# A change to a kernel

A Trainium2 kernel in raw Bass. Each change is traced through the code before it is run; then its result is given, and at the end why.

## The inputs

From the reference program:

~~~python
D_MODEL = 1024
BATCH = 1
SEQ = 512
DEPTH = 2
DEC_BATCH = 1
DEC_SEQ = 64
PAST_LEN = 128
CHUNK = 64
LEFT_CHUNKS = 8
BAND_PAST = LEFT_CHUNKS * CHUNK
BAND = BAND_PAST + CHUNK
N_HEADS = 16
HEAD_DIM = D_MODEL // N_HEADS
REL_CLIP = 128
N_REL = 2 * REL_CLIP + 1
CONV_WIDTH = 31
CONV_STATE = CONV_WIDTH - 1
N_GROUPS = 4
EXPERTS_PER_GROUP = 8
N_EXPERTS = N_GROUPS * EXPERTS_PER_GROUP
TOP_K_IN_GROUP = 2
D_EXPERT = D_MODEL // 4
N_MIXERS = 2
N_ATTN_LAYERS = (DEPTH + 1) // 2
N_CONV_LAYERS = DEPTH // 2
RMS_EPS = 1e-6
LN_EPS = 1e-5
KV_KEEP = min(BAND_PAST, PAST_LEN)
kernel_name = 'streaming_chunkattn_conformerconv_hmoe'
_drawn_inputs = setup_inputs
def setup_inputs(seed: int = 0) -> dict:
    key = jax.random.key(seed)
    ks = jax.random.split(key, 26)
    f32 = jnp.float32
    D = D_MODEL
    A, C, L = N_ATTN_LAYERS, N_CONV_LAYERS, DEPTH
    def nrm(k, shape, scale):
        return jax.random.normal(k, shape, f32) * scale
    return {
        'x_prompt': nrm(ks[0], (BATCH, SEQ, D), 1.0),
        'x_sample': nrm(ks[1], (DEC_BATCH, DEC_SEQ, D), 1.0),
        'cache_attn_k': nrm(ks[2], (A, DEC_BATCH, KV_KEEP, N_HEADS, HEAD_DIM), 1.0),
        'cache_attn_v': nrm(ks[3], (A, DEC_BATCH, KV_KEEP, N_HEADS, HEAD_DIM), 1.0),
        'cache_conv': nrm(ks[4], (C, DEC_BATCH, CONV_STATE, D), 0.5),
        'norm_mix': 1.0 + nrm(ks[5], (L, D), 0.05),
        'norm_ffn': 1.0 + nrm(ks[6], (L, D), 0.05),
        'norm_final': 1.0 + nrm(ks[7], (D,), 0.05),
        'w_qkv': nrm(ks[8], (A, D, 3 * D), D ** -0.5),
        'w_o': nrm(ks[9], (A, D, D), D ** -0.5),
        'rel_table': nrm(ks[10], (A, N_HEADS, N_REL), 0.5),
        'w_pw1': nrm(ks[11], (C, D, 2 * D), D ** -0.5),
        'b_pw1': nrm(ks[12], (C, 2 * D), 0.02),
        'w_dw': nrm(ks[13], (C, CONV_WIDTH, D), CONV_WIDTH ** -0.5),
        'b_dw': nrm(ks[14], (C, D), 0.02),
        'ln_g': 1.0 + nrm(ks[15], (C, D), 0.05),
        'ln_b': nrm(ks[16], (C, D), 0.02),
        'w_pw2': nrm(ks[17], (C, D, D), D ** -0.5),
        'b_pw2': nrm(ks[18], (C, D), 0.02),
        'w_group': nrm(ks[19], (L, D, N_GROUPS), D ** -0.5),
        'b_group': nrm(ks[20], (L, N_GROUPS), 0.01),
        'w_router': nrm(ks[21], (L, D, N_EXPERTS), D ** -0.5),
        'b_router': nrm(ks[22], (L, N_EXPERTS), 0.01),
        'w_gate': nrm(ks[23], (L, N_EXPERTS, D, D_EXPERT), D ** -0.5),
        'w_up': nrm(ks[24], (L, N_EXPERTS, D, D_EXPERT), D ** -0.5),
        'w_down': nrm(ks[25], (L, N_EXPERTS, D_EXPERT, D), D_EXPERT ** -0.5),
    }
def setup_inputs(seed=0):
    import zlib
    import numpy as np
    out = dict(_drawn_inputs(seed))
    spreads = {}
    factors = {'ln_b': 2.939}
    for name, (base, spread) in spreads.items():
        noise = np.random.default_rng([zlib.crc32(name.encode()), seed]).standard_normal(out[name].shape)
        drawn = base * np.exp(spread * noise) if base else spread * noise
        out[name] = __import__('jax').numpy.asarray(drawn.astype(out[name].dtype))
    for name, factor in factors.items():
        out[name] = (out[name] * factor).astype(out[name].dtype)
    return out
~~~

## The kernel

This version passes the check below. Parts that the changes do not touch are left out, as marked.

~~~python
from contextlib import ExitStack
import concourse.bass as bass
from concourse import mybir
F32 = mybir.dt.float32
I32 = mybir.dt.int32
ALU = mybir.AluOpType
ACT = mybir.ActivationFunctionType
AX = mybir.AxisListType
P = 128
TAPS_HALF = 64
BIG = 3.0e38
class Steps:
    def __init__(self, engine, sem):
        self.engine, self.sem, self.base, self.count = engine, sem, 0, 0
    def done(self, instruction):
        instruction.then_inc(self.sem, 1)
        self.count += 1
        self.engine.wait_ge(self.sem, self.base + self.count)
    def enter(self, turn, per_turn):
        self.base, self.start = turn * per_turn + self.count, self.count
        self.count = 0
    def leave(self, turns, per_turn):
        assert self.count == per_turn, self.count
        self.base, self.count = 0, self.start + turns * per_turn
def encoder(nc, x_prompt, x_sample, cache_attn_k, cache_attn_v, cache_conv,
# ... lines 26 to 29 left out
    SEQ, D = x_prompt.shape[1:]
    DEC = x_sample.shape[1]
    TOKENS = SEQ + DEC
    TILES = SEQ // P + 1
    rows = [P] * (TILES - 1) + [DEC]
    C = D // P
    KEEP, HEADS, HD = cache_attn_k.shape[2:]
    PAIRS = HEADS // 2
    NREL = rel_rev.shape[2]
    CHUNK = TAPS_HALF
    TAPS = w_dw.shape[1]
    STATE = TAPS - 1
    GROUPS = w_group.shape[2]
    EXPERTS = w_router.shape[2]
    PER_GROUP = EXPERTS // GROUPS
    FE = w_gate.shape[3]
    FC = FE // P
    LAYERS = w_gate.shape[0]
    HALF = D // 2
    CAP = P // 2
    EPAIRS = EXPERTS // 2
    MAXQ = (TOKENS - 1) // CAP
    OVER = 2 * ((2 * TOKENS // CAP + 1) // 2)
    OPAIRS = OVER // 2
    RC = GROUPS + EXPERTS
    assert HD == CHUNK == DEC and HEADS * HD == D and KEEP == P and C == 8 and FC == 2
    SCALE = float(HD) ** -0.5
    KCOLS = SEQ + KEEP + DEC
    WIN = 2 * P
    EXT = P - 1 + WIN
    SPAN = STATE + SEQ + STATE + DEC
    OUTS = SPAN - STATE
    UNITS = 2 * TILES
    with ExitStack() as ctx:
        def sb(name, shape, dt=F32):
            return ctx.enter_context(nc.sbuf_tensor(name, shape, dt))
        def sem(name):
            return ctx.enter_context(nc.semaphore(name))
        bank = [ctx.enter_context(nc.psum_tensor(f"bank{i}", [P, 512], F32)) for i in range(8)]
        bias_rows = nc.dram_tensor("bias_rows", [P, HEADS, EXT], F32).ap()
        SLOTS = (EXPERTS + OVER) * CAP
        x_sorted = nc.dram_tensor("x_sorted", [SLOTS, D], F32).ap()
        y_sorted = nc.dram_tensor("y_sorted", [SLOTS, D], F32).ap()
        x = sb("x", [P, TILES, D])
        xn_flat = sb("xn_flat", [P, TILES * D])
# ... lines 75 to 77 left out
        gain = sb("gain", [P, 2, D])
        ident = sb("ident", [P, P])
# ... lines 80 to 90 left out
        tok = sb("tok", [P, 24, TILES])
        down_iota = sb("down_iota", [P, EXPERTS])
        up_iota = sb("up_iota", [P, EXPERTS])
        qrow = sb("qrow", [P, MAXQ])
        qcmp = sb("qcmp", [P, TILES, EXPERTS])
        ecnt = sb("ecnt", [P, 6, EXPERTS])
# ... lines 97 to 102 stand in the diff
        up_i = sb("up_i", [P, OVER + EXPERTS], I32)
        slot = sb("slot", [P, 2, TILES], I32)
        gate_w = sb("gate_w", [P, 2, TILES])
        soft = sb("soft", [P, 3, 5])
        xn = xn_flat[:].rearrange("p (j d) -> p j d", j=TILES)
        xn_cp = xn_flat[:].rearrange("p (j c q) -> p j q c", j=TILES, c=C)
        xt = xt_flat[:, 0:C * TOKENS].rearrange("p (c t) -> p c t", c=C)
        yg = xt_flat[:].rearrange("p (j d) -> p j d", j=TILES)
        def cut(flat, sizes):
            out, at = [], 0
            for n in sizes:
                out.append(flat[:, at:at + n])
                at += n
            assert at <= flat.shape[1], (at, flat.shape)
            return out
        W3 = 3 * C * P
        part = cut(ring[:, 0, :], [W3, W3] + [2 * TOKENS, KCOLS, (TILES + 1) * P] * 2)
# ... lines 120 to 123 left out
        part = cut(ring[:, 1, :], [HEADS * WIN, C * D])
        bias_flat = part[0]
        bias = part[0].rearrange("p (h m) -> p h m", h=HEADS)
        wo_sb = part[1].rearrange("p (c n) -> p c n", c=C)
        part = cut(work[:], [5 * SEQ, 2 * SEQ, 2 * 2 * P, 2 * P, EXT + 1])
# ... lines 129 to 136 left out
        part = cut(work[:], [D, D, D, D, FE, FE, FE, D])
        xe = part[0:2]
        xte = [a.rearrange("p (c r) -> p c r", c=C) for a in part[2:4]]
        sg, hid, hts = part[4], part[5], part[6].rearrange("p (c r) -> p c r", c=FC)
        hid_cp = hid.rearrange("p (c q) -> p q c", c=FC)
        ysb = [part[7], gain[:, 1, :]]
        part = cut(work[:], [2 * C * P, 2 * C * P, SPAN, SPAN, TOKENS])
        wp = [part[s].rearrange("p (w c n) -> p w c n", w=2, c=C) for s in range(2)]
        u = part[2:4]
        sig = part[4]
        dw_flat = xn_flat[:, 0:C * TOKENS]
        dw = dw_flat.rearrange("p (c t) -> p c t", c=C)
# ... lines 149 to 161 stand in the diff
        ident0 = sem("ident0")
        rel_in = sem("rel_in"); rel_ext = sem("rel_ext"); rel_out = sem("rel_out"); bias_in = sem("bias_in")
        bias_masked = sem("bias_masked"); zeros_in = sem("zeros_in"); wo_in = sem("wo_in")
        squares = sem("squares"); meansq = sem("meansq"); rooted = sem("rooted"); normed = sem("normed")
        turned = sem("turned"); turn_ev_a = sem("turn_ev_a"); turn_ev_d = sem("turn_ev_d")
        dve_steps = sem("dve_steps"); act_steps = sem("act_steps"); pool_steps = sem("pool_steps")
        wa_in = [sem(f"wa_in{s}") for s in range(2)]; vc_in = [sem(f"vc_in{s}") for s in range(2)]
        q_mm = sem("q_mm"); k_mm = sem("k_mm"); small_mm = sem("small_mm"); v_mm = sem("v_mm"); v4_mm = sem("v4_mm")
        q_ev = sem("q_ev"); k_ev = sem("k_ev"); small_ev = sem("small_ev"); v_ev = sem("v_ev"); v4_ev = sem("v4_ev")
        score_mm = sem("score_mm"); score_free = sem("score_free"); maxed = sem("maxed"); exped = sem("exped")
        probs = sem("probs"); pt_mm = sem("pt_mm"); pt_ev = sem("pt_ev"); os_mm = sem("os_mm"); os_ev = sem("os_ev")
        op_mm = sem("op_mm"); op_ev = sem("op_ev"); krow_mm = sem("krow_mm"); krow_ev = sem("krow_ev")
        kv_out = [sem(f"kv_out{s}") for s in range(2)]
        proj_mm = sem("proj_mm"); proj_ev = sem("proj_ev")
        route_mm = sem("route_mm"); gates_max = sem("gates_max"); gates_exp = sem("gates_exp")
        second = sem("second"); second_exp = sem("second_exp"); picks = sem("picks"); ranks = sem("ranks")
        routed = sem("routed"); scattered = sem("scattered"); gathered = [sem(f"gathered{j}") for j in range(TILES)]
        combined = sem("combined")
        class ExpertSems:
            def __init__(self, tag, slots=2):
                two = lambda n: [sem(f"{tag}_{n}{s}") for s in range(slots)]
                self.y_free = sem(f"{tag}_y_free") if slots == 1 else None
                self.x_in, self.gu_in, self.dn_in, self.y_out = two("x_in"), two("gu_in"), two("dn_in"), two("y_out")
                (self.xt_mm, self.xt_ev_a, self.xt_ev_d, self.gu_mm, self.silu, self.hid, self.ht_mm, self.ht_ev,
                 self.dn_mm, self.y_ev_a, self.y_ev_d) = (
                    sem(f"{tag}_{n}") for n in ("xt_mm", "xt_ev_a", "xt_ev_d", "gu_mm", "silu", "hid", "ht_mm", "ht_ev",
                                                "dn_mm", "y_ev_a", "y_ev_d"))
        base = ExpertSems("ex")
        extras = [ExpertSems(f"ov{l}", 1) for l in range(LAYERS)]
        extra_end = sem("extra_end")
# ... lines 192 to 198 stand in the diff
        y_ready = sem("y_ready"); out_done = sem("out_done")
        dyn = bass.ds
        FREE = 1
        def norm_act(act, steps, n):
            for j in range(TILES):
                r = rows[j]
# ... lines 205 to 210 left out
        def norm_dve(dve, steps, n):
            dve.wait_ge(squares, TILES * (n + 1))
            nc.vector.tensor_scalar(ss[:, 1, :], ss[:, 0, :], 1.0 / D, 1e-6, ALU.mult, ALU.add).then_inc(meansq, 1)
# ... lines 214 to 217 left out
            for j in range(TILES):
# ... lines 219 to 223 left out
                nc.vector.scalar_tensor_tensor(out, src, ss[0:r, 2, j:j + 1], g, ALU.mult, ALU.mult).then_inc(normed, 1)
        def turn_pe(pe, n):
            for j in range(TILES):
                r = rows[j]
                pe.wait_ge(normed, TILES * n + j + 1)
                at = TILES * n + j
                if at >= 2:
                    pe.wait_ge(turn_ev_a, at - 1)
                    pe.wait_ge(turn_ev_d, at - 1)
# ... lines 233 to 237 left out
        def turn_copy(eng, copy, n, j, half, done):
            r, at = rows[j], TILES * n + j
# ... lines 240 to 261 left out
        def project_pe(pe, n, act_t, w):
            for j in range(TILES):
                for h in range(2):
                    at = 2 * TILES * n + 2 * j + h
# ... lines 266 to 272 left out
        def project_dve(dve, steps, n, bias_row):
            for j in range(TILES):
                for h in range(2):
                    at = 2 * TILES * n + 2 * j + h
# ... lines 277 to 408 left out
        def attn_act(act, steps):
            def query_copy(n, s):
                act.wait_ge(q_mm, n + 1)
                for h in range(2):
                    hd = slice(h * HD, (h + 1) * HD)
                    ins = nc.scalar.activation(qz[s][hd, h, 0:SEQ], bank[0][hd, :], ACT.Copy, scale=SCALE)
# ... lines 415 to 469 left out
        def attn_dve(dve, steps):
# ... lines 471 to 481 left out
            def add_bias(n, uu):
# ... lines 483 to 495 left out
                nc.vector.tensor_tensor(prob[0:q, b, far:nk], src[0:q, far:nk],
                                        bias_flat[0:q, dyn(hh * WIN + b0, near)], ALU.add).then_inc(score_free, 1)
# ... lines 498 to 500 left out
            def normalise(n, uu):
# ... lines 502 to 505 left out
                nc.vector.tensor_scalar(prob[0:q, b, 0:nk], prob[0:q, b, 0:nk], soft[0:q, 2, b:b + 1], None,
                                        ALU.mult).then_inc(probs, 1)
            def sample_copy(n):
                dve.wait_ge(os_mm, n + 1)
                nc.vector.tensor_copy(xn_flat[:, dyn(n * TOKENS + SEQ, DEC)], bank[2][:, 0:DEC]).then_inc(os_ev, 1)
            def prompt_copy(n):
                dve.wait_ge(op_mm, n + 1)
                nc.vector.tensor_copy(xn_flat[:, dyn(n * TOKENS, SEQ)], bank[7][:]).then_inc(op_ev, 1)
            def pair(n, s, k, more):
# ... lines 515 to 517 left out
                for uu in range(UNITS):
                    normalise(n, uu)
                    if uu + 2 < UNITS:
                        add_bias(n, uu + 2)
                    if uu == 3:
                        sample_copy(n)
                        if more:
                            key_copy(n + 1, s2)
                    if uu == 9 and more:
                        value_copy(n + 1, s2, k2)
# ... lines 528 to 534 stand in the diff
            dve.wait_ge(bias_masked, 1)
            key_copy(0, 0)
            value_copy(0, 0, 0)
            value4_copy(0, 0, 0)
            PER = 2 * UNITS
            with dve.Fori(0, PAIRS // 2 - 1) as it:
                steps.enter(it, PER)
# ... lines 542 to 548 left out
        def heads2d(a):
            return a.rearrange("t h d -> t (h d)")
        def attn_sync(sp):
            wq = w_qkv[0].rearrange("(p c) n -> p c n", c=C)
            def load(n, s):
                for w in range(3):
                    sp.dma_start(wa[s][:, w, :, :], wq[:, :, dyn(w * D + n * P, P)]).then_inc(wa_in[s], 16)
# ... lines 556 to 575 stand in the diff
                    sp.wait_ge(v4_mm, n + 1)
# ... lines 577 to 582 stand in the diff
                pool.wait_ge(v_ev, n + 1)
                pool.wait_ge(v4_ev, n + 1)
                for src, dst in ((k_rows[:, s, 0, :], kp_out[0, 0]), (vv[s][:, TILES - 2, :], vp_out[0, 0])):
# ... lines 586 to 594 stand in the diff
            pe.wait_ge(small_in, 64 * (l + 1))
            for j in range(TILES):
                for c in range(C):
                    mm = nc.tensor.matmul(bank[4][0:rows[j], j * RC:(j + 1) * RC], xt_tile(c, j), router_w[:, c, :],
                                          start=c == 0, stop=c == C - 1)
            mm.then_inc(route_mm, 1)
# ... lines 601 to 615 left out
        def router_dve(dve, steps, l):
# ... lines 617 to 648 left out
            V.tensor_tensor(picked[:], hot[:, 0, :, :], hot[:, 1, :, :], ALU.add).then_inc(picks, 1)
# ... lines 650 to 659 left out
            for q in range(MAXQ):
                do(V.tensor_scalar(ecnt[:, 2, :], ecnt[:, 0, :], float(CAP * (q + 1)), None, ALU.is_gt))
                do(V.tensor_tensor(ecnt[:, 1, :], ecnt[:, 1, :], ecnt[:, 2, :], ALU.add))
            do(V.memset(ecnt[:, 3, :], 0.0))
            do(V.tensor_tensor_scan(ecnt[:, 4, :], ecnt[:, 1, :], ecnt[:, 3, :], 0.0, ALU.add, ALU.add))
            do(V.tensor_tensor(ecnt[:, 5, :], ecnt[:, 4, :], ecnt[:, 1, :], ALU.subtract))
            do(V.tensor_tensor(ocmp[:], orow[:].unsqueeze(2).to_broadcast([P, OVER, EXPERTS]),
# ... lines 667 to 673 stand in the diff
                                 (8, over_tiles(up_iota[:])), (9, over_tiles(ecnt[:, 5, :]))):
                    do(V.tensor_tensor(qcmp[:], h, col, ALU.mult))
                    do(V.tensor_reduce(tok[:, out, :], qcmp[:], AX.X, ALU.add))
                do(V.memset(tok[:, 10, :], 0.0))
                for q in range(MAXQ):
                    do(V.tensor_scalar(tok[:, 11, :], tok[:, 7, :], float(CAP * (q + 1)), None, ALU.is_ge))
# ... lines 680 to 684 left out
                do(V.tensor_tensor(tok[:, 12, :], tok[:, 12, :], tok[:, 13, :], ALU.mult))
                do(V.tensor_tensor(tok[:, 12, :], tok[:, 12, :], tok[:, 8, :], ALU.add))
                do(V.tensor_tensor(tok[:, 12, :], tok[:, 12, :], tok[:, 10, :], ALU.subtract))
                do(V.scalar_tensor_tensor(tok[:, 14, :], tok[:, 12, :], float(CAP), tok[:, 7, :], ALU.mult, ALU.add))
                V.tensor_copy(slot[:, k, :], tok[:, 14, :]).then_inc(routed, 1)
        def scatter_pool(pool, l):
# ... lines 691 to 697 stand in the diff
                                            xn[0:rows[j], j, :], None, bounds_check=SLOTS - 1,
                                            oob_is_err=True).then_inc(scattered, 16)
        def gather_pool(pool, l):
            for s in range(2):
                pool.wait_ge(base.y_out[s], 16 * (EPAIRS // 2) * (l + 1) + 16)
            pool.wait_ge(extra_end, l + 1)
            pool.wait_ge(scattered, 16 * 2 * TILES * (l + 1))
            for j in range(TILES):
                for k in range(2):
                    dst = (xn, yg)[k]
                    pool.indirect_dma_start(dst[0:rows[j], j, :], None, y_sorted,
                                            bass.IndirectOffsetOnAxis(slot[0:rows[j], k, j:j + 1], 0),
                                            bounds_check=SLOTS - 1, oob_is_err=True).then_inc(gathered[j], 16)
        def combine_dve(dve, steps, l):
            for j in range(TILES):
# ... lines 713 to 716 left out
                nc.vector.scalar_tensor_tensor(x[0:r, j, :], yg[0:r, j, :], gate_w[0:r, 1, j:j + 1],
                                               x[0:r, j, :], ALU.mult, ALU.add).then_inc(combined, 1)
        def ex_turn_pe(pe, m, i, s, k):
            pe.wait_ge(m.x_in[s], 16 * (k + 1))
            pe.wait_ge(m.xt_ev_a, i + FREE)
            pe.wait_ge(m.xt_ev_d, i + FREE)
# ... lines 723 to 725 left out
        def ex_up_pe(pe, m, i, s, k, loads):
            pe.wait_ge(m.xt_ev_a, i + 1 + FREE)
            pe.wait_ge(m.xt_ev_d, i + 1 + FREE)
# ... lines 729 to 735 left out
        def ex_down_pe(pe, m, i, s, k, loads):
# ... lines 737 to 743 left out
            pe.wait_ge(m.y_ev_d, i + FREE)
# ... lines 745 to 751 left out
        def ex_turn_copy(eng, copy, m, i, s, half, done):
            eng.wait_ge(m.xt_mm, i + 1)
            copy(xte[s][:, 4 * half:4 * half + 4, :], bank[half][:].rearrange("p (c r) -> p c r", c=4)).then_inc(done, 1)
        def ex_silu_act(act, m, i, s):
            act.wait_ge(m.gu_mm, i + 1)
            act.wait_ge(m.hid, i + FREE)
            nc.scalar.activation(sg, bank[2 + s][:, 0:FE], ACT.Silu).then_inc(m.silu, 1)
        def ex_hid_dve(dve, m, i, s):
            dve.wait_ge(m.silu, i + 1)
            nc.vector.tensor_tensor(hid_cp, sg.rearrange("p (q c) -> p q c", c=FC),
                                    bank[2 + s][:, FE:2 * FE].rearrange("p (q c) -> p q c", c=FC), ALU.mult).then_inc(m.hid, 1)
# ... lines 763 to 765 left out
        def ex_y_copy(eng, copy, m, i, s, k, half, done):
            eng.wait_ge(m.dn_mm, i + 1)
            if m is base:
                eng.wait_ge(m.y_out[s], 16 * k + 16)
            else:
                eng.wait_ge(m.y_free, i + FREE)
            copy(ysb[s][:, half * HALF:(half + 1) * HALF], bank[5 + half][:]).then_inc(done, 1)
        def rows_of(a, i):
            return a[dyn(i * P, P), :]
        def turns(eng, body, l, steps=None):
            first = EPAIRS * l
            with eng.Fori(0, EPAIRS // 2 - 1) as it:
                for s in range(2):
                    body(first + 2 * it + s, s, first // 2 + it, 2 * it + s, True)
# ... lines 780 to 788 stand in the diff
            def body(i, s, k, local, more):
                ex_up_pe(pe, base, i, s, k, 2)
                if more:
                    ex_turn_pe(pe, base, i + 1, (s + 1) % 2, k + (s + 1) // 2)
                ex_down_pe(pe, base, i, s, k, 1)
            turns(pe, body, l)
            extra = extras[l]
            def further(i):
                ex_turn_pe(pe, extra, i, 0, i)
                ex_up_pe(pe, extra, i, 0, i, 4)
                ex_down_pe(pe, extra, i, 0, i, 2)
            extra_turns(pe, l, further)
        def experts_act(act, l):
            ex_turn_copy(act, nc.scalar.copy, base, EPAIRS * l, 0, 0, base.xt_ev_a)
            def body(i, s, k, local, more):
                ex_silu_act(act, base, i, s)
                if more:
                    ex_turn_copy(act, nc.scalar.copy, base, i + 1, (s + 1) % 2, 0, base.xt_ev_a)
                ex_y_copy(act, nc.scalar.copy, base, i, s, k, 0, base.y_ev_a)
            turns(act, body, l)
            extra = extras[l]
            def further(i):
                ex_turn_copy(act, nc.scalar.copy, extra, i, 0, 0, extra.xt_ev_a)
                ex_silu_act(act, extra, i, 0)
                ex_y_copy(act, nc.scalar.copy, extra, i, 0, i, 0, extra.y_ev_a)
            extra_turns(act, l, further)
        def experts_dve(dve, l):
            ex_turn_copy(dve, nc.vector.tensor_copy, base, EPAIRS * l, 0, 1, base.xt_ev_d)
            def body(i, s, k, local, more):
                ex_hid_dve(dve, base, i, s)
                if more:
                    ex_turn_copy(dve, nc.vector.tensor_copy, base, i + 1, (s + 1) % 2, 1, base.xt_ev_d)
                ex_ht_dve(dve, base, i)
                ex_y_copy(dve, nc.vector.tensor_copy, base, i, s, k, 1, base.y_ev_d)
            turns(dve, body, l)
            extra = extras[l]
            def further(i):
                ex_turn_copy(dve, nc.vector.tensor_copy, extra, i, 0, 1, extra.xt_ev_d)
                ex_hid_dve(dve, extra, i, 0)
                ex_ht_dve(dve, extra, i)
                ex_y_copy(dve, nc.vector.tensor_copy, extra, i, 0, i, 1, extra.y_ev_d)
            extra_turns(dve, l, further)
        def gu_load(sp, l, p, s):
            for w, src in enumerate((w_gate, w_up)):
                sp.dma_start(wgu[s][:, w, :, :, :].rearrange("p e c f -> p e (c f)"),
                             src[l, dyn(2 * p, 2)].rearrange("e (p c) f -> p e (c f)", c=C)).then_inc(base.gu_in[s], 16)
        def dn_load(sp, l, p, s):
            sp.dma_start(wdn[s].rearrange("p e c n -> p e (c n)"),
                         w_down[l, dyn(2 * p, 2)].rearrange("e (p c) n -> p e (c n)", c=FC)).then_inc(base.dn_in[s], 16)
        def first_loads(sp, l, s):
            if s == 0 and l == 0:
                sp.wait_ge(op_ev, PAIRS + FREE)
                for b in range(2):
                    sp.wait_ge(kv_out[b], 64 * PAIRS // 2 + 16)
# ... lines 843 to 846 left out
        def experts_sync(sp, l):
            sp.wait_ge(scattered, 16 * 2 * TILES * (l + 1))
            for s in range(2):
                sp.dma_start(xe[s], rows_of(x_sorted, s)).then_inc(base.x_in[s], 16)
            def body(i, s, k, local, more):
                if local is not None and not isinstance(local, int):
                    sp.wait_ge(base.xt_mm, i + 1)
                    sp.dma_start(xe[s], rows_of(x_sorted, local + 2)).then_inc(base.x_in[s], 16)
                    sp.wait_ge(base.gu_mm, i + 1)
                    gu_load(sp, l, local + 2, s)
                    sp.wait_ge(base.dn_mm, i + 1)
                    dn_load(sp, l, local + 2, s)
# ... lines 859 to 869 stand in the diff
                    for w, src in enumerate((w_gate, w_up)):
                        sp.dma_start(wgu[0][:, w, e, :, :].rearrange("p c f -> p (c f)"),
# ... lines 872 to 884 stand in the diff
            def load(cc, s):
                for w in range(2):
                    sp.dma_start(wp[s][:, w, :, :], wp1[:, :, dyn(w * D + cc * P, P)]).then_inc(wp_in[s], 16)
            for s in range(2):
                load(s, s)
            sp.dma_start(w2, w_pw2[0].rearrange("(c p) n -> p c n", p=P)).then_inc(w2_in, 16)
            sp.dma_start(raw[0:TAPS, :], w_dw[0]).then_inc(raw_in, 16)
            for n, row in enumerate((b_dw[0], ln_g[0], ln_b[0], b_pw1[0, 0:D], b_pw1[0, D:2 * D])):
                sp.dma_start(raw[TAPS + n:TAPS + n + 1, :], row.rearrange("(a n) -> a n", a=1)).then_inc(raw_in, 16)
            first_loads(sp, 1, 0)
            with sp.Fori(0, C // 2 - 1) as it:
                for s in range(2):
                    sp.wait_ge(glu_mm, 2 * it + s + 1)
                    load(2 * it + s + 2, s)
        def conv_small_pe(pe):
# ... lines 900 to 903 left out
            pe.wait_ge(x_in, 48)
            for c in range(C):
                mm = nc.tensor.transpose(bank[6][:, c * STATE:(c + 1) * STATE], conv_cache[0:STATE, c * P:(c + 1) * P],
                                         ident[0:STATE, 0:STATE])
            mm.then_inc(raw_mm, 1)
        def conv_pe(pe):
# ... lines 910 to 929 stand in the diff
            mm.then_inc(last_mm, 1)
            pe.wait_ge(conv_done, C + CONV_LEAD)
            for c in range(C):
                nc.tensor.matmul(bank[5][:], mean_w[:], dw[:, c, 0:SEQ], start=c == 0, stop=c == C - 1)
            for c in range(C):
                mm = nc.tensor.matmul(bank[6][:, 0:DEC], mean_w[:], dw[:, c, SEQ:TOKENS], start=c == 0, stop=c == C - 1)
# ... lines 936 to 946 left out
        def conv_act(act, steps):
            act.wait_ge(raw_mm, 1)
            nc.scalar.copy(chan, bank[5][:, 0:C * NV].rearrange("p (c v) -> p c v", c=C)).then_inc(raw_ev, 1)
            act.wait_ge(raw_mm, 2)
            nc.scalar.copy(state, bank[6][:, 0:C * STATE].rearrange("p (c k) -> p c k", c=C)).then_inc(raw_ev, 1)
            act.wait_ge(raw_ev, 2)
            def fill(n, s):
                act.wait_ge(conv_done, n - 1 + CONV_LEAD)
                nc.scalar.copy(cvec[s], chan_flat[:, dyn(n * NV, NV)])
                nc.scalar.copy(u[s][:, STATE + SEQ:2 * STATE + SEQ],
                               state_flat[:, dyn(n * STATE, STATE)]).then_inc(u_filled, 1)
# ... lines 958 to 969 stand in the diff
                for s in range(2):
                    chunk(2 * it + s, s)
            act.wait_ge(last_mm, 1)
            for h in range(2):
                ins = nc.scalar.copy(last_rows[0:2 * STATE, h * HALF:(h + 1) * HALF], bank[h][0:2 * STATE, :])
            ins.then_inc(last_ev, 1)
# ... lines 976 to 978 left out
            nc.scalar.activation(sig[:], sig[:], ACT.Sqrt).then_inc(std_done, 1)
            act.wait_ge(scaled, 1)
            for c in range(C):
                nc.scalar.activation(dw[:, c, :], dw[:, c, :], ACT.Silu, bias=chan[:, c, TAPS + 2:TAPS + 3],
                                     scale=chan[:, c, TAPS + 1:TAPS + 2]).then_inc(swished, 1)
        CONV_LEAD = 2
        conv_cache = sb("conv_cache", [STATE, D])
        last_rows = raw
# ... lines 987 to 1019 stand in the diff
                            bank[6][:, 0:DEC].unsqueeze(1).to_broadcast([P, C, DEC]), ALU.subtract).then_inc(centred, 1)
            dve.wait_ge(var_mm, 1)
            V.tensor_scalar(sig[:, 0:SEQ], bank[5][:], 1e-5, None, ALU.add)
            V.tensor_scalar(sig[:, SEQ:TOKENS], bank[6][:, 0:DEC], 1e-5, None, ALU.add).then_inc(var_ev, 1)
            dve.wait_ge(std_done, 1)
            steps.done(V.reciprocal(sig[:], sig[:]))
            V.tensor_tensor(dw, dw, sig[:].unsqueeze(1).to_broadcast([P, C, TOKENS]), ALU.mult).then_inc(scaled, 1)
            dve.wait_ge(gain_in, 16 * B_PW2_LOAD)
            project_dve(dve, steps, 1, gain[:, 0, :])
        CONSTS = 5
        block = ctx.enter_context(nc.Block())
        @block.sync
        def _(sp):
            xp = x_prompt[0].rearrange("(j p) d -> p j d", p=P)
            sp.dma_start(x[:, 0:TILES - 1, :], xp).then_inc(x_in, 16)
            sp.dma_start(x[0:DEC, TILES - 1, :], x_sample[0]).then_inc(x_in, 16)
            sp.dma_start(gain[:, 0, :], broadcast(norm_mix[0])).then_inc(gain_in, 16)
            attn_sync(sp)
            sp.dma_start(conv_cache[:], cache_conv[0, 0]).then_inc(x_in, 16)
            for l in range(LAYERS):
                sp.wait_ge(normed, TILES * (2 * l + 1))
                if l == 1:
                    sp.dma_start(gain[:, 0, :], broadcast(b_pw2[0])).then_inc(gain_in, 16)
                    conv_sync(sp)
                    sp.wait_ge(last_ev, 1)
                    sp.dma_start(cp_out[0, 0], last_rows[0:STATE, :]).then_inc(out_done, 16)
                    sp.dma_start(cs_out[0, 0], last_rows[STATE:2 * STATE, :]).then_inc(out_done, 16)
                    sp.wait_ge(proj_ev, 2 * TILES * 2)
                    sp.wait_ge(out_done, 32)
                sp.dma_start(gain[:, 0, :], broadcast(norm_ffn[l])).then_inc(gain_in, 16)
# ... lines 1050 to 1057 left out
                sp.dma_start(gain[:, 0, :], broadcast(norm_mix[l + 1] if l + 1 < LAYERS else norm_final)).then_inc(gain_in, 16)
# ... lines 1059 to 1064 left out
        def _(pool):
            steps = Steps(pool, pool_steps)
            for t, fill, cmp, pat, mult, b in ((ident, 1.0, ALU.not_equal, [[-1, P]], 1, 0),):
                steps.done(pool.memset(t[:], 0.0))
                pool.affine_select(out=t[:], in_=t[:], compare_op=cmp, fill=fill, base=b, pattern=pat,
                                   channel_multiplier=mult).then_inc(ident0, 1)
# ... lines 1071 to 1079 left out
            steps.done(pool.memset(ss[:], 1.0))
            steps.done(pool.iota(down_i[:], [[-1, EXPERTS]], base=EXPERTS, channel_multiplier=0))
            steps.done(pool.iota(up_i[:], [[1, OVER + EXPERTS]], base=0, channel_multiplier=0))
            steps.done(pool.tensor_copy(down_iota[:], down_i[:]))
            steps.done(pool.tensor_copy(up_iota[:], up_i[:, 0:EXPERTS]))
            steps.done(pool.tensor_copy(orow[:], up_i[:, 0:OVER]))
# ... lines 1086 to 1093 stand in the diff
                gather_pool(pool, l)
        @block.scalar
        def _(act):
            steps = Steps(act, act_steps)
            act.wait_ge(consts, CONSTS)
            norm_act(act, steps, 0)
# ... lines 1100 to 1112 left out
        def _(dve):
# ... lines 1114 to 1116 left out
            V.tensor_copy(rel_sb[0:HEADS, 0:P - 1], rel_sb[0:HEADS, P - 1:P].to_broadcast([HEADS, P - 1])).then_inc(rel_ext, 1)
            dve.wait_ge(consts, CONSTS)
# ... lines 1119 to 1175 left out
~~~

## The check

Each version is built for the chip and then run in the instruction-level simulator with its race detector on. The run must end, and the outputs must be finite and agree with the reference within bounds. A version can fail by a data race, a semaphore race, a deadlock, NaN or inf, wrong values, a read of memory that it has not written, or a refusal by the build. The simulator fills memory that was never written with NaN and refuses most reads of bytes that still belong to an earlier tile.

## Change 1, to the kernel above

~~~diff
--- before.py
+++ after.py
@@ -97,6 +97,8 @@
         orow = sb("orow", [P, OVER])
         ocmp = sb("ocmp", [P, OVER, EXPERTS])
         oexp = sb("oexp", [P, OVER])
+        ofew = sb("ofew", [P, OPAIRS])
+        opairs = sb("opairs", [P, 1])
         over_expert = sb("over_expert", [P, OVER], I32)
         over_count = sb("over_count", [P, 1], I32)
         down_i = sb("down_i", [P, EXPERTS], I32)
@@ -149,13 +151,15 @@
         w2 = ring[:, 1, 0:C * D].rearrange("p (c n) -> p c n", c=C)
         NV = TAPS + 5
         rest = ring[:, 1, C * D:]
-        part = cut(rest, [C * NV, C * STATE, NV, NV, C * 2 * STATE, OUTS, OUTS])
+        PE_TAPS = 6
+        part = cut(rest, [C * NV, C * STATE, NV, NV, C * 2 * STATE, OUTS, OUTS, PE_TAPS * P, PE_TAPS * P])
         chan_flat, state_flat, last_flat = part[0], part[1], part[4]
         chan = part[0].rearrange("p (c v) -> p c v", c=C)
         state = part[1].rearrange("p (c k) -> p c k", c=C)
         cvec = part[2:4]
         last_u = part[4].rearrange("p (c k) -> p c k", c=C)
         acc = part[5:7]
+        diag = [a.rearrange("p (t q) -> p t q", t=PE_TAPS) for a in part[7:9]]
         raw = gain[:, 1, :]
         sq = xt_flat[:, 0:C * TOKENS]
         x_in = sem("x_in"); small_in = sem("small_in"); gain_in = sem("gain_in"); consts = sem("consts")
@@ -192,7 +196,7 @@
         raw_in = sem("raw_in"); raw_mm = sem("raw_mm"); raw_ev = sem("raw_ev")
         wp_in = [sem(f"wp_in{s}") for s in range(2)]; w2_in = sem("w2_in")
         glu_mm = sem("glu_mm"); sig_done = sem("sig_done"); glu_done = sem("glu_done"); cvec_done = sem("cvec_done")
-        u_filled = sem("u_filled"); last_done = sem("last_done"); conv_done = sem("conv_done")
+        u_filled = sem("u_filled"); last_done = sem("last_done"); conv_done = sem("conv_done"); diag_done = sem("diag_done"); conv_mm = sem("conv_mm")
         last_mm = sem("last_mm"); last_ev = sem("last_ev")
         mean_mm = sem("mean_mm"); centred = sem("centred"); sq_done = sem("sq_done"); var_mm = sem("var_mm")
         var_ev = sem("var_ev"); std_done = sem("std_done"); scaled = sem("scaled"); swished = sem("swished")
@@ -528,7 +532,7 @@
                         value4_copy(n + 1, s2, k2)
                 prompt_copy(n)
             dve.sem_inc(score_free, SC_LEAD)
-            for begins_free in (op_ev, glu_done, *(x for m in (base, *extras) for x in (m.xt_ev_d, m.y_ev_d, m.hid))):
+            for begins_free in (op_ev, *(x for m in (base, *extras) for x in (m.xt_ev_d, m.y_ev_d, m.hid))):
                 dve.sem_inc(begins_free, FREE)
             dve.wait_ge(bias_in, 16)
             nc.vector.memset(bias[0:CHUNK, :, WIN - CHUNK:WIN], -BIG).then_inc(bias_masked, 1)
@@ -556,20 +560,17 @@
                 sp.dma_start(kcache[:, s, :], heads2d(cache_attn_k[0, 0])[:, cols(n)]).then_inc(wa_in[s], 16)
             def load_v(n, s):
                 sp.dma_start(vv[s][:, TILES, :], heads2d(cache_attn_v[0, 0])[:, cols(n)]).then_inc(vc_in[s], 16)
-            for s in range(2):
-                load(s, s)
-                load_v(s, s)
             sp.dma_start(rel_sb[0:HEADS, P - 1:P - 1 + WIN], rel_rev[0, :, 0:WIN]).then_inc(rel_in, 16)
+            load(0, 0)
+            load_v(0, 0)
             sp.wait_ge(rel_ext, 1)
             sp.dma_start(bias_rows.rearrange("r h m -> h r m"),
                          rel_sb[0:HEADS, 0:EXT].unsqueeze(1).to_broadcast([HEADS, P, EXT])).then_inc(rel_out, 16)
+            load(1, 1)
+            load_v(1, 1)
             sp.wait_ge(rel_out, 16)
             sp.dma_start(bias, bass.AP(bias_rows.tensor, P - 1, [[HEADS * EXT - 1, P], [EXT, HEADS], [1, WIN]])).then_inc(bias_in, 16)
             sp.dma_start(wo_sb, w_o[0].rearrange("(c p) n -> p c n", p=P)).then_inc(wo_in, 16)
-            sp.wait_ge(consts, CONSTS)
-            for s, (a, b) in enumerate(((0, OPAIRS // 2), (OPAIRS // 2, OPAIRS))):
-                sp.dma_start(y_sorted[EXPERTS * CAP + a * P:EXPERTS * CAP + b * P, :].rearrange("(a p) d -> p a d", p=P),
-                             gain[:, 1, :].unsqueeze(1).to_broadcast([P, b - a, D])).then_inc(base.y_out[s], 16)
             with sp.Fori(0, PAIRS // 2 - 1) as it:
                 for s in range(2):
                     n = 2 * it + s
@@ -577,6 +578,10 @@
                     load(n + 2, s)
                     sp.wait_ge(os_mm, n + 1)
                     load_v(n + 2, s)
+            sp.wait_ge(consts, CONSTS)
+            for s, (a, b) in enumerate(((0, OPAIRS // 2), (OPAIRS // 2, OPAIRS))):
+                sp.dma_start(y_sorted[EXPERTS * CAP + a * P:EXPERTS * CAP + b * P, :].rearrange("(a p) d -> p a d", p=P),
+                             gain[:, 1, :].unsqueeze(1).to_broadcast([P, b - a, D])).then_inc(base.y_out[s], 16)
         def attn_pool(pool):
             def store(n, s):
                 pool.wait_ge(krow_ev, n + 1)
@@ -586,9 +591,15 @@
                     pool.dma_start(heads2d(dst)[:, cols(n)], src).then_inc(kv_out[s], 16)
                 for src, dst in ((k_rows[0:DEC, s, 1, :], ks_out[0, 0]), (vv[s][0:DEC, TILES - 1, :], vs_out[0, 0])):
                     pool.dma_start(heads2d(dst)[KEEP - DEC:KEEP, cols(n)], src).then_inc(kv_out[s], 16)
+            zeros = lambda a: gain[:, 1, :].unsqueeze(1).to_broadcast([P, a, D])
+            x_rows = x_sorted.rearrange("(a p) d -> p a d", p=P)
+            few = SLOTS // P // PAIRS
             with pool.Fori(0, PAIRS // 2) as it:
                 for s in range(2):
                     store(2 * it + s, s)
+                    pool.dma_start(x_rows[:, dyn((2 * it + s) * few, few), :], zeros(few)).then_inc(zeros_in, 16)
+            rest = SLOTS // P - PAIRS * few
+            pool.dma_start(x_rows[:, PAIRS * few:SLOTS // P, :], zeros(rest)).then_inc(zeros_in, 16)
         def router_pe(pe, l):
             pe.wait_ge(turn_ev_a, TILES * (2 * l + 2))
             pe.wait_ge(turn_ev_d, TILES * (2 * l + 2))
@@ -667,7 +678,9 @@
                                ecnt[:, 4, :].unsqueeze(1).to_broadcast([P, OVER, EXPERTS]), ALU.is_ge))
             do(V.tensor_reduce(oexp[:], ocmp[:], AX.X, ALU.add))
             do(V.tensor_scalar(over_expert[:], oexp[:], float(EXPERTS - 1), None, ALU.min))
-            do(V.tensor_copy(over_count[:], ecnt[:, 4, EXPERTS - 1:EXPERTS]))
+            do(V.tensor_scalar(ofew[:], orow[:, 0:OVER:2], ecnt[:, 4, EXPERTS - 1:EXPERTS], None, ALU.is_lt))
+            do(V.tensor_reduce(opairs[:], ofew[:], AX.X, ALU.add))
+            do(V.tensor_copy(over_count[:], opairs[:]))
             for k in range(2):
                 h = hot[:, k, :, :]
                 for out, col in ((7, bank[5][:, 0:TILES * EXPERTS].rearrange("p (j e) -> p j e", e=EXPERTS)),
@@ -691,7 +704,7 @@
             pool.wait_ge(routed, 2 * (l + 1))
             pool.wait_ge(normed, TILES * (2 * l + 2))
             if l == 0:
-                pool.wait_ge(zeros_in, 16)
+                pool.wait_ge(zeros_in, 16 * (PAIRS + 1))
             for j in range(TILES):
                 for k in range(2):
                     pool.indirect_dma_start(x_sorted, bass.IndirectOffsetOnAxis(slot[0:rows[j], k, j:j + 1], 0),
@@ -780,9 +793,9 @@
             for s in range(2):
                 body(first + EPAIRS - 2 + s, s, (first + EPAIRS) // 2 - 1, EPAIRS - 2 + s, s == 0)
         def extra_turns(eng, l, body):
-            count = eng.value_load(over_count[0:1, 0:1], min_val=0, max_val=OVER)
+            count = eng.value_load(over_count[0:1, 0:1], min_val=0, max_val=OPAIRS)
             with eng.If(count > 0):
-                with eng.Fori(0, OPAIRS) as it:
+                with eng.Fori(0, count) as it:
                     body(it)
         def experts_pe(pe, l):
             ex_turn_pe(pe, base, EPAIRS * l, 0, EPAIRS // 2 * l)
@@ -859,11 +872,8 @@
                 sp.wait_ge(base.y_ev_a, i + 1 + FREE)
                 sp.wait_ge(base.y_ev_d, i + 1 + FREE)
                 sp.dma_start(rows_of(y_sorted, local), ysb[s]).then_inc(base.y_out[s], 16)
-            turns(sp, body, l)
-            for s in range(2):
-                sp.wait_ge(base.y_out[s], 16 * (EPAIRS // 2) * (l + 1) + 16)
             extra = extras[l]
-            def further(o):
+            def extra_loads(o):
                 sp.dma_start(xe[0], rows_of(x_sorted, EPAIRS + o)).then_inc(extra.x_in[0], 16)
                 for e in range(2):
                     expert = sp.value_load(over_expert[0:1, dyn(2 * o + e, 1)], min_val=0, max_val=EXPERTS - 1)
@@ -872,13 +882,29 @@
                                      src[l, dyn(expert, 1)].rearrange("e (p c) f -> p (e c f)", c=C)).then_inc(extra.gu_in[0], 16)
                     sp.dma_start(wdn[0][:, e, :, :].rearrange("p c n -> p (c n)"),
                                  w_down[l, dyn(expert, 1)].rearrange("e (p c) n -> p (e c n)", c=FC)).then_inc(extra.dn_in[0], 16)
+            def extra_store(o):
                 sp.wait_ge(extra.y_ev_a, o + 1 + FREE)
                 sp.wait_ge(extra.y_ev_d, o + 1 + FREE)
                 sp.dma_start(rows_of(y_sorted, EPAIRS + o), ysb[0]).then_inc(extra.y_out[0], 16)
                 sp.wait_ge(extra.y_out[0], 16 * (o + 1))
                 sp.sem_inc(extra.y_free, 1)
             sp.sem_inc(extra.y_free, FREE)
-            extra_turns(sp, l, further)
+            count = sp.value_load(over_count[0:1, 0:1], min_val=0, max_val=OPAIRS)
+            with sp.Fori(0, EPAIRS // 2 - 1) as it:
+                for s in range(2):
+                    body(EPAIRS * l + 2 * it + s, s, 0, 2 * it + s, True)
+            body(EPAIRS * (l + 1) - 2, 0, 0, EPAIRS - 2, True)
+            with sp.If(count > 0):
+                extra_loads(0)
+            body(EPAIRS * (l + 1) - 1, 1, 0, EPAIRS - 1, False)
+            for s in range(2):
+                sp.wait_ge(base.y_out[s], 16 * (EPAIRS // 2) * (l + 1) + 16)
+            with sp.If(count > 1):
+                with sp.Fori(1, count) as o:
+                    extra_store(o - 1)
+                    extra_loads(o)
+            with sp.If(count > 0):
+                extra_store(count - 1)
             sp.sem_inc(extra_end, 1)
         def conv_sync(sp):
             wp1 = w_pw1[0].rearrange("(p c) n -> p c n", c=C)
@@ -910,20 +936,34 @@
             conv_small_pe(pe)
             pe.wait_ge(turn_ev_a, TILES * 3)
             pe.wait_ge(turn_ev_d, TILES * 3)
-            def chunk(n, s, k):
+            def glu(n, s, k):
                 pe.wait_ge(wp_in[s], 32 * (k + 1))
-                pe.wait_ge(glu_done, n + FREE)
+                pe.wait_ge(glu_done, n - 1 + CONV_LEAD)
                 for w in range(2):
                     for c in range(C):
-                        nc.tensor.matmul(bank[w][:], wp[s][:, w, c, :], xt[:, c, 0:SEQ], start=c == 0, stop=c == C - 1)
+                        nc.tensor.matmul(bank[3 * s + w][:], wp[s][:, w, c, :], xt[:, c, 0:SEQ], start=c == 0, stop=c == C - 1)
                 for w in range(2):
                     for c in range(C):
-                        mm = nc.tensor.matmul(bank[2][:, w * DEC:(w + 1) * DEC], wp[s][:, w, c, :], xt[:, c, SEQ:TOKENS],
-                                              start=c == 0, stop=c == C - 1)
+                        mm = nc.tensor.matmul(bank[3 * s + 2][:, w * DEC:(w + 1) * DEC], wp[s][:, w, c, :],
+                                              xt[:, c, SEQ:TOKENS], start=c == 0, stop=c == C - 1)
                 mm.then_inc(glu_mm, 1)
-            with pe.Fori(0, C // 2) as it:
+            def taps(n, s):
+                pe.wait_ge(glu_done, n + 1 + CONV_LEAD)
+                pe.wait_ge(diag_done, n + 1)
+                pe.wait_ge(conv_done, n + CONV_LEAD)
+                for b, at, m in ((6, 0, SEQ), (7, STATE + SEQ, DEC)):
+                    for t in range(PE_TAPS):
+                        mm = nc.tensor.matmul(bank[b][:, 0:m], diag[s][:, t, :], u[s][:, at + t:at + t + m],
+                                              start=t == 0, stop=t == PE_TAPS - 1)
+                mm.then_inc(conv_mm, 1)
+            glu(0, 0, 0)
+            with pe.Fori(0, C // 2 - 1) as it:
                 for s in range(2):
-                    chunk(2 * it + s, s, it)
+                    glu(2 * it + s + 1, 1 - s, it + s)
+                    taps(2 * it + s, s)
+            glu(C - 1, 1, C // 2 - 1)
+            for s in range(2):
+                taps(C - 2 + s, s)
             pe.wait_ge(last_done, C + FREE)
             for c in range(C):
                 mm = nc.tensor.transpose(bank[c // 4][0:2 * STATE, (c % 4) * P:(c % 4 + 1) * P], last_u[:, c, :], ident[:])
@@ -958,12 +998,15 @@
             def chunk(n, s):
                 fill(n, s)
                 act.wait_ge(u_filled, n + 1)
+                for t in range(PE_TAPS):
+                    ins = nc.scalar.activation(diag[s][:, t, :], ident[:], ACT.Copy, scale=cvec[s][:, t:t + 1])
+                ins.then_inc(diag_done, 1)
                 act.wait_ge(glu_mm, n + 1)
-                act.wait_ge(glu_done, n + FREE)
+                act.wait_ge(glu_done, n + CONV_LEAD)
                 g = cvec[s][:, TAPS + 4:TAPS + 5]
-                nc.scalar.activation(sig[:, 0:SEQ], bank[1][:], ACT.Sigmoid, bias=g)
-                nc.scalar.activation(sig[:, SEQ:TOKENS], bank[2][:, DEC:2 * DEC], ACT.Sigmoid, bias=g).then_inc(sig_done, 1)
-                act.wait_ge(glu_done, n + 1 + FREE)
+                nc.scalar.activation(sig[:, 0:SEQ], bank[3 * s + 1][:], ACT.Sigmoid, bias=g)
+                nc.scalar.activation(sig[:, SEQ:TOKENS], bank[3 * s + 2][:, DEC:2 * DEC], ACT.Sigmoid, bias=g).then_inc(sig_done, 1)
+                act.wait_ge(glu_done, n + 1 + CONV_LEAD)
                 nc.scalar.copy(last_flat[:, dyn(2 * n * STATE, STATE)], u[s][:, SEQ:SEQ + STATE])
                 nc.scalar.copy(last_flat[:, dyn((2 * n + 1) * STATE, STATE)], u[s][:, SPAN - STATE:SPAN]).then_inc(last_done, 1)
             with act.Fori(0, C // 2) as it:
@@ -987,33 +1030,44 @@
         def conv_dve(dve, steps):
             V = nc.vector
             dve.sem_inc(conv_done, CONV_LEAD)
+            dve.sem_inc(glu_done, CONV_LEAD)
             for s in range(2):
                 steps.done(V.memset(u[s][:, 0:STATE], 0.0))
-            def chunk(n, s):
+            def gated(n, s):
                 a = cvec[s][:, TAPS + 3:TAPS + 4]
                 dve.wait_ge(u_filled, n + 1)
                 dve.wait_ge(sig_done, n + 1)
+                V.scalar_tensor_tensor(u[s][:, STATE:STATE + SEQ], bank[3 * s][:], a, sig[:, 0:SEQ], ALU.add, ALU.mult)
+                V.scalar_tensor_tensor(u[s][:, SPAN - DEC:SPAN], bank[3 * s + 2][:, 0:DEC], a, sig[:, SEQ:TOKENS],
+                                       ALU.add, ALU.mult).then_inc(glu_done, 1)
+                dve.wait_ge(glu_done, n + 1 + CONV_LEAD)
+            def taps(n, s):
+                w = lambda t: cvec[s][:, t:t + 1]
+                t = PE_TAPS
+                steps.done(V.tensor_scalar(acc[s], u[s][:, t:t + OUTS], w(t), cvec[s][:, TAPS:TAPS + 1], ALU.mult, ALU.add))
+                for t in range(PE_TAPS + 1, TAPS):
+                    steps.done(V.scalar_tensor_tensor(acc[s], u[s][:, t:t + OUTS], w(t), acc[s], ALU.mult, ALU.add))
+            def add(n, s):
+                dve.wait_ge(conv_mm, n + 1)
                 dve.wait_ge(last_done, n + FREE)
-                V.scalar_tensor_tensor(u[s][:, STATE:STATE + SEQ], bank[0][:], a, sig[:, 0:SEQ], ALU.add, ALU.mult)
-                V.scalar_tensor_tensor(u[s][:, SPAN - DEC:SPAN], bank[2][:, 0:DEC], a, sig[:, SEQ:TOKENS],
-                                       ALU.add, ALU.mult).then_inc(glu_done, 1)
-                dve.wait_ge(glu_done, n + 1 + FREE)
-                w = lambda t: cvec[s][:, t:t + 1]
-                steps.done(V.tensor_scalar(acc[s], u[s][:, 0:OUTS], w(0), cvec[s][:, TAPS:TAPS + 1], ALU.mult, ALU.add))
-                for t in range(1, TAPS - 1):
-                    steps.done(V.scalar_tensor_tensor(acc[s], u[s][:, t:t + OUTS], w(t), acc[s], ALU.mult, ALU.add))
-                t = TAPS - 1
-                V.scalar_tensor_tensor(xn_flat[:, dyn(n * TOKENS, SEQ)], u[s][:, t:t + SEQ], w(t),
-                                       acc[s][:, 0:SEQ], ALU.mult, ALU.add)
-                V.scalar_tensor_tensor(xn_flat[:, dyn(n * TOKENS + SEQ, DEC)], u[s][:, SPAN - DEC:SPAN], w(t),
-                                       acc[s][:, OUTS - DEC:OUTS], ALU.mult, ALU.add).then_inc(conv_done, 1)
+                V.tensor_tensor(xn_flat[:, dyn(n * TOKENS, SEQ)], bank[6][:], acc[s][:, 0:SEQ], ALU.add)
+                V.tensor_tensor(xn_flat[:, dyn(n * TOKENS + SEQ, DEC)], bank[7][:, 0:DEC], acc[s][:, OUTS - DEC:OUTS],
+                                ALU.add).then_inc(conv_done, 1)
             dve.wait_ge(raw_ev, 2)
-            PER = 2 * (TAPS - 1)
-            with dve.Fori(0, C // 2) as it:
+            gated(0, 0)
+            PER = 2 * (TAPS - PE_TAPS)
+            with dve.Fori(0, C // 2 - 1) as it:
                 steps.enter(it, PER)
                 for s in range(2):
-                    chunk(2 * it + s, s)
-            steps.leave(C // 2, PER)
+                    taps(2 * it + s, s)
+                    gated(2 * it + s + 1, 1 - s)
+                    add(2 * it + s, s)
+            steps.leave(C // 2 - 1, PER)
+            taps(C - 2, 0)
+            gated(C - 1, 1)
+            add(C - 2, 0)
+            taps(C - 1, 1)
+            add(C - 1, 1)
             dve.wait_ge(mean_mm, 1)
             V.tensor_tensor(dw[:, :, 0:SEQ], dw[:, :, 0:SEQ], bank[5][:].unsqueeze(1).to_broadcast([P, C, SEQ]), ALU.subtract)
             V.tensor_tensor(dw[:, :, SEQ:TOKENS], dw[:, :, SEQ:TOKENS],
@@ -1086,8 +1140,6 @@
             pool.sem_inc(consts, CONSTS)
             pool.dma_start(heads2d(ks_out[0, 0])[0:KEEP - DEC, :], heads2d(cache_attn_k[0, 0])[DEC:KEEP, :]).then_inc(kv_out[0], 16)
             pool.dma_start(heads2d(vs_out[0, 0])[0:KEEP - DEC, :], heads2d(cache_attn_v[0, 0])[DEC:KEEP, :]).then_inc(kv_out[1], 16)
-            pool.dma_start(x_sorted.rearrange("(a p) d -> p a d", p=P),
-                           gain[:, 1, :].unsqueeze(1).to_broadcast([P, SLOTS // P, D])).then_inc(zeros_in, 16)
             attn_pool(pool)
             for l in range(LAYERS):
                 scatter_pool(pool, l)
~~~

### Trace

1. The hunks in order.
 - `ofew`, `opairs`: new SBUF tensors.
 - `cut(rest, ...)` gains two `diag` pieces.
 - New semaphores `diag_done`, `conv_mm`.
 - `glu_done` leaves the FREE list.
 - `attn_sync` loads are reordered, and the `y_sorted` zeroing moves after the loop.
 - `attn_pool` zeroes `x_sorted` in pieces; `scatter_pool` waits for `16 * (PAIRS + 1)`.
 - `over_count` now counts pairs; `extra_turns` loops to `count`.
 - `experts_sync` inlines its turns and issues extra loads early.
 - `conv_pe` uses banks 0-2 and 3-5 by slot, with tap matmuls in banks 6 and 7.
 - `conv_act` builds `diag`; `conv_dve` is split into `gated`, `taps`, `add`.
 - The old single zeroing DMA is removed.

2. Space in `rest`. With C=8, TAPS=31, NV=36, STATE=30, SPAN=636, OUTS=606, the pieces are 288+240+36+36+480+606+606 = 2292, plus 2*768 = 3828 words. `ring[:, 1, :]` already holds HEADS*WIN + C*D = 4096+8192 = 12288, so at least 4096 words remain after `C * D`. It fits.

3. Zeroing. OVER = 2*((1152//64+1)//2) = 18, SLOTS = 50*64 = 3200, SLOTS//P = 25, few = 25//8 = 3. Pieces 0..23 come from eight DMAs and piece 24 from the last. That is nine increments of 16, matching `16 * (PAIRS + 1)` = 144. All rows are covered before the scatter. The `y_sorted` zeroing still gives `base.y_out[s]` its first 16, which `ex_y_copy` waits for with `16 * k + 16`.

4. Pair count. For T overflow tiles, `orow[:, 0:OVER:2]` is 0,2,..,16, so the `is_lt` sum is ceil(T/2), at most 9 = OPAIRS. The scalar is a `[P, 1]` fp32 SBUF operand, legal on VectorE. `over_count` is written before the `routed` increments, and SP's wait on `scattered` follows them, so the early `value_load` on SP reads finished data.

5. DVE step counts in the convolution. `taps` issues 1 + (31-7) = 25 steps, two per trip, and PER = 2*(31-6) = 50. They agree.

6. Does the new convolution order deadlock? For n=0: PE runs glu(0), needing `glu_done` >= 1, given by `sem_inc(glu_done, 2)`. glu(1) needs 2, also given. taps(0) needs `glu_done` 3 (gated(0)), `diag_done` 1, `conv_done` 2. DVE runs gated(0), taps(0), gated(1), add(0). gated(1) needs ACT chunk 1, whose fill needs `conv_done` >= 2, already present. At n=4, fill(4) needs `conv_done` 5, i.e. adds 0..2, and DVE reaches gated(4) after add(2). At the end glu(7), taps(6), taps(7) match gated(7), add(6), add(7). No cycle appears.

7. Reuse of `cvec[s]`, `diag[s]`, `u[s]`. fill(n) waits for `conv_done` n+1, so add(n-2) is done, and add(n-2) waited on `conv_mm`, so PE has finished with slot s. Banks 6 and 7 in taps(n) wait for `conv_done` n+2, i.e. add(n-1). These close.

8. Banks 3 to 5 are new to `glu`. Who else holds them then? `conv_act` begins with `act.wait_ge(raw_mm, 1)` and `nc.scalar.copy(chan, bank[5][:, 0:C * NV]...)`, so bank 5 carries the transposed parameters in columns 0..287 until ACT copies them out, signalling `raw_ev`. glu(1, 1, 0) writes `bank[3 * s + 2][:, w * DEC:(w + 1) * DEC]` = bank 5, columns 0..127. Does anything make PE wait for that copy?
 - `wp_in[1]` >= 32 comes from SP loads, which do not wait on `raw_ev`.
 - `glu_done` >= 1-1+2 = 2 is met by `dve.sem_inc(glu_done, CONV_LEAD)`, issued before `dve.wait_ge(raw_ev, 2)`.
 - `turn_ev_a` >= 15 counts ACT turn copies. These must precede the copies in `conv_act` in ACT's order, since the rest of `conv_act` waits for `glu_mm`, which PE gives only after 15. They therefore do not cover the later bank 5 copy.
 - taps(0), which waits on `diag_done`, comes after glu(1) in PE order.

 The printed end of `conv_small_pe` increments `raw_mm` and waits for no `raw_ev`. Its left-out first lines come before the second `raw_mm` increment. The earlier kernel used banks 0, 1 and 2 here, disjoint from 5. So the ACT read of bank 5 and the PE write to the same columns are unordered. glu(0) makes an overlap in time unlikely, but no semaphore orders them. The Trainium skill's PSUM page says that TensorE writing and ScalarE reading one bank and quadrant needs a semaphore guard.

9. Bank 6 holds the transposed state and is next written by taps(0). taps(0) waits for `diag_done` 1, which ACT gives after `act.wait_ge(raw_ev, 2)`. Closed.

10. `experts_sync`: the line `sp.sem_inc(extra.y_free, FREE)` formerly came after the waits on `base.y_out[s]`; now it comes before all base bodies. Does anything else protect `ysb[0]`? body(EPAIRS-2) issues the store from `ysb[0]`, then `extra_loads(0)` goes out with no wait on `base.y_out[0]`. PE starts the extra pair from `extra.x_in[0]` and `gu_in`. ACT and DVE then run `ex_y_copy` with `eng.wait_ge(m.y_free, i + FREE)`, i.e. 0+1 = 1, already met, and write `ysb[0]`. The base copy for local 15 waits only on `y_out[1]`. SP's wait for `base.y_out[0]` orders neither ACT nor DVE. So the DMA read of `ysb[0]` and the extra pair's write are unordered whenever `count > 0`. At 36 assignments per expert on average against CAP 64, an overflow is plausible but depends on data.

11. Other extra buffers. `extra_loads(0)` overwrites `xe[0]`, `wgu[0]`, `wdn[0]` after `y_ev_a` and `y_ev_d` of pair EPAIRS-2, which follow its `dn_mm`; PE is finished with them. Later loads follow `extra_store(o - 1)`. These hold.

12. Weighing: the counts, space and progress hold, and values would probably come out right on the usual timing. Two accesses lost or never had an order. Bank 5 between ACT's `chan` copy and glu(1) is present on every input. `ysb[0]` between the last even base store and the first extra copy comes earlier, in layer 0, if an overflow occurs. Both are data races, and the race detector is expected to report one.

Verdict before the run: it fails with a data race (chance of passing: 7 in 100).

### Result

The version failed with a data race.

~~~text
PsumBankConflict: PSUM bank conflict (core 0): PE WRITE(bank5) and the earlier Activation READ(bank5) both use PSUM bank 5, partitions 0-31, and nothing orders them: the earlier instruction is Activation instruction #324 and engine PE is only synchronized with Activation instructions through #323.
Prior Instruction I-1380 : ACT TensorCopy wait:S[raw_mm]>=1 out=[dt.float32@ring_set+20480:[[24576, 128], [1, 288]]] in=[dt.float32@bank5_set:[[512, 128], [1, 288]]]  update:S[raw_ev]++1
Current Instruction I-5091 :  PE Matmult out=[dt.float32@bank5_set:[[512, 128], [1, 64]]] in=[dt.float32@xt_flat_set+512:[[5120, 128], [1, 64]], dt.float32@work_set+2048:[[5952, 128], [1, 128]]] start_tensor_calc=True stop_tensor_calc=False tile_size=(128, 128) tile_position=(0, 0) 
Prior Instruction Traceback:
  File
~~~

## Trying a fix

Step 8 found it: Activation #324 is the `chan` copy, columns 0-287; the PE write, columns 0-63 of bank 5, is the first bank 5 matmul of `glu(1, 1, 0)`. PE must wait for `raw_ev`. Step 10's `ysb[0]` slip is mended too: `y_free` follows the base stores.

~~~diff
--- before.py
+++ after.py
@@ -889,5 +889,4 @@
                 sp.wait_ge(extra.y_out[0], 16 * (o + 1))
                 sp.sem_inc(extra.y_free, 1)
-            sp.sem_inc(extra.y_free, FREE)
             count = sp.value_load(over_count[0:1, 0:1], min_val=0, max_val=OPAIRS)
             with sp.Fori(0, EPAIRS // 2 - 1) as it:
@@ -900,4 +899,5 @@
             for s in range(2):
                 sp.wait_ge(base.y_out[s], 16 * (EPAIRS // 2) * (l + 1) + 16)
+            sp.sem_inc(extra.y_free, FREE)
             with sp.If(count > 1):
                 with sp.Fori(1, count) as o:
@@ -958,4 +958,5 @@
                 mm.then_inc(conv_mm, 1)
             glu(0, 0, 0)
+            pe.wait_ge(raw_ev, 2)
             with pe.Fori(0, C // 2 - 1) as it:
                 for s in range(2):
~~~

`raw_ev` reaches 2 only after both ACT copies, and both `raw_mm` increments precede `glu(0)`, so the wait adds no cycle. `glu(0)` touches only banks 0-2. Delayed `y_free` holds the extra copies, not the base pairs SP awaits, so it cannot deadlock either. Semaphore totals and space stay unchanged. The main risk is a further race in the reordered convolution or expert loads that the first error hid. Chance of passing: 77 in 100.

The patched version passed the check.

The run confirms that `pe.wait_ge(raw_ev, 2)` closes the bank 5 race; the patched version was not run on a chip. That both `raw_mm` increments precede `glu(0)` rests in part on left-out lines: only the second is printed. That wait cures the fault and leaves `glu(0, 0, 0)` free to overlap. "Step 10's `ysb[0]` slip is mended too" is false: that pair was ordered already. Moving `y_free` adds more order than needed, holding the first extra output copy until both base stores land; no run tested it alone.

## Why change 1 failed

Two engines on one PSUM bank and quadrant need an order; the rule is in the message and the Trainium skill's PSUM page. Before the change, the next PE write to bank 5, the means, came after `conv_done`, hence after DVE's `raw_ev` wait.

On a chip nothing orders the pair either. By that page an overlap raises `PSUM_COLLISION` and mostly returns wrong data; `glu(0)` running first makes it unlikely in time (not run).

The trace in hindsight. Step 8 decided it, and the results settle it.
 - Step 10 is false in "are unordered". The extra `xe[0]` load follows the `ysb[0]` store on SP's queue, and both span 128 partitions, so 16 engines each. Within one ring a later packet's write comes after an earlier packet's read. PE waits for all of `extra.x_in` before the `dn_mm` that the extra copy needs, so the store has read `ysb[0]` by then.
 - Step 12's "Two accesses lost or never had an order" and "Both are data races" are false likewise: only the bank 5 pair is unordered.

The failing run got past layer 0 with `y_free` in its early place and without a report, though whether an overflow occurred is not printed. The patched version moves that line, so its pass says nothing about step 10.

To carry over. When a change moves matmul output to further PSUM banks, list every read and write of those banks by another engine in the same quadrants and find the wait that orders each pair, discounting semaphore credit given in advance.
